# A change to a kernel

A Trainium2 kernel in raw Bass. Each change is traced through the code before it is run; then its result is given, and at the end why.

## The inputs

From the reference program:

~~~python
D_MODEL = 2048
BATCH = 1
SEQ = 256
DEPTH = 2
CHUNK = 64
Q_BLOCK = 128
EPS = 1e-6
M_HEADS = 4
M_DQK = 128
M_DV = 256
F_HEADS = 8
F_DH = 128
G_HEADS = 4
G_DK = 256
G_DV = 512
G_RANK = 16
G_TAU = 16.0
D_FF = 5632
CONV_W = 3
N_EVEN = (DEPTH + 1) // 2
N_ODD = DEPTH // 2
EVEN_SIZES = (M_HEADS * M_DQK, M_HEADS * M_DQK, M_HEADS * M_DV, M_HEADS * M_DV, 2 * M_HEADS,
              F_HEADS * F_DH, F_HEADS * F_DH, F_HEADS * F_DH, F_HEADS)
EVEN_IN = sum(EVEN_SIZES)
EVEN_OUT = M_HEADS * M_DV + F_HEADS * F_DH
ODD_SIZES = (G_HEADS * G_DK, G_HEADS * G_DK, G_HEADS * G_DV, G_HEADS * G_DV, G_RANK)
ODD_IN = sum(ODD_SIZES)
ODD_OUT = G_HEADS * G_DV
kernel_name = "hybrid_mlstm_fox_gla_convffn_block"
_drawn_inputs = setup_inputs
def setup_inputs(seed: int = 0) -> dict:
    key = jax.random.key(seed)
    ks = jax.random.split(key, 24)
    nrm = jax.random.normal
    d = D_MODEL
    x = nrm(ks[0], (BATCH, SEQ, d), jnp.float32)
    c = nrm(ks[1], (BATCH, d), jnp.float32)
    ada_w = nrm(ks[2], (DEPTH, d, 6 * d), jnp.float32) * (0.5 * d ** -0.5)
    ada_b = 0.02 * nrm(ks[3], (DEPTH, 6 * d), jnp.float32)
    norm_w = 1.0 + 0.05 * nrm(ks[4], (DEPTH, 4, d), jnp.float32)
    even_in_w = nrm(ks[5], (N_EVEN, d, EVEN_IN), jnp.float32) * d ** -0.5
    i_b = 0.1 * nrm(ks[6], (N_EVEN, M_HEADS), jnp.float32)
    f_b = jnp.linspace(3.0, 6.0, M_HEADS)[None, :] + 0.1 * nrm(ks[7], (N_EVEN, M_HEADS), jnp.float32)
    m_gate_b = jnp.concatenate([i_b, f_b], axis=-1)
    m_norm_w = 1.0 + 0.05 * nrm(ks[8], (N_EVEN, M_HEADS * M_DV), jnp.float32)
    fox_f_b = jnp.linspace(1.0, 4.0, F_HEADS)[None, :] + 0.1 * nrm(ks[9], (N_EVEN, F_HEADS), jnp.float32)
    even_out_w = nrm(ks[10], (N_EVEN, EVEN_OUT, d), jnp.float32) * EVEN_OUT ** -0.5
    odd_in_w = nrm(ks[11], (N_ODD, d, ODD_IN), jnp.float32) * d ** -0.5
    gla_a_w2 = nrm(ks[12], (N_ODD, G_RANK, G_HEADS * G_DK), jnp.float32) * G_RANK ** -0.5
    gla_a_b = 0.1 * nrm(ks[13], (N_ODD, G_HEADS * G_DK), jnp.float32)
    gla_norm_w = 1.0 + 0.05 * nrm(ks[14], (N_ODD, G_HEADS * G_DV), jnp.float32)
    odd_out_w = nrm(ks[15], (N_ODD, ODD_OUT, d), jnp.float32) * ODD_OUT ** -0.5
    ffn_in_w = nrm(ks[16], (DEPTH, d, 2 * D_FF), jnp.float32) * d ** -0.5
    ffn_conv_w = nrm(ks[17], (DEPTH, CONV_W, 1, 2 * D_FF), jnp.float32) * CONV_W ** -0.5
    ffn_conv_b = 0.02 * nrm(ks[18], (DEPTH, 2 * D_FF), jnp.float32)
    ffn_out_w = nrm(ks[19], (DEPTH, D_FF, d), jnp.float32) * D_FF ** -0.5
    return {"x": x, "c": c, "ada_w": ada_w, "ada_b": ada_b, "norm_w": norm_w,
            "even_in_w": even_in_w, "m_gate_b": m_gate_b, "m_norm_w": m_norm_w,
            "fox_f_b": fox_f_b, "even_out_w": even_out_w, "odd_in_w": odd_in_w,
            "gla_a_w2": gla_a_w2, "gla_a_b": gla_a_b, "gla_norm_w": gla_norm_w,
            "odd_out_w": odd_out_w, "ffn_in_w": ffn_in_w, "ffn_conv_w": ffn_conv_w,
            "ffn_conv_b": ffn_conv_b, "ffn_out_w": ffn_out_w}
def setup_inputs(seed=0):
    import zlib
    import numpy as np
    out = dict(_drawn_inputs(seed))
    spreads = {}
    factors = {'m_norm_w': 4.709, 'gla_a_b': 3.974, 'gla_norm_w': 3.87, 'ffn_conv_b': 3.638}
    for name, (base, spread) in spreads.items():
        noise = np.random.default_rng([zlib.crc32(name.encode()), seed]).standard_normal(out[name].shape)
        drawn = base * np.exp(spread * noise) if base else spread * noise
        out[name] = jnp.asarray(drawn.astype(out[name].dtype))
    for name, factor in factors.items():
        out[name] = (out[name] * factor).astype(out[name].dtype)
    return out
~~~

## The kernel

This version passes the check below. Parts that the changes do not touch are left out, as marked.

~~~python
from contextlib import ExitStack
import numpy as np
import concourse.bass as bass
from concourse import mybir
F32 = mybir.dt.float32
F32R = mybir.dt.float32r
U8 = mybir.dt.uint8
ALU = mybir.AluOpType
ACT = mybir.ActivationFunctionType
AX_X = mybir.AxisListType.X
P = 128
T = 256
TB = T // P
D = 2048
DK = D // P
EPS = 1e-6
LAYERS = 2
M_HEADS, M_DQK, M_DV = 4, 128, 256
F_HEADS, F_DH = 8, 128
G_HEADS, G_DK, G_DV, G_RANK, G_TAU = 4, 256, 512, 16, 16.0
D_FF = 5632
CONV_W = 3
GATES = 16
UNIT = DK * P
RAW_SLOTS, SPLIT_SLOTS = 4, 2
PIECE = 1024
PIECES = D // P * (D // PIECE)
SECTIONS = 6 * LAYERS
HEAD_SLOTS = 8
HEAD_USES = DK // RAW_SLOTS
FF_GROUPS = (16, 16, 12)
LEVELS = 8
NEG = -1e30
class Phase:
    def __init__(self, kind, layer, bodies, units, ada, group=0, dest=0, side=None, side0=0, ring=(0, 1)):
        self.kind, self.layer, self.bodies, self.units, self.ada = kind, layer, bodies, units, ada
        self.group, self.dest, self.side, self.side0 = group, dest, side, side0
        self.per_body = sum(ada)
        self.k_units = len(range(0, FF_GROUPS[group], 4)) if kind == "ff_down" else 4
# ... lines 40 to 45 stand in the diff
    def place(self, n, t, a, pairs):
        self.n0, self.t0, self.a0, self.pairs = n, t, a, pairs
        self.end = n + self.bodies * self.units
        self.a_end = a + self.bodies * self.per_body
        self.closes = self.per_body > 0 and self.a_end % PIECES == 0
        pairs += 2 * self.bodies if self.kind == "ff_up" else 0
        return self.end, t + self.bodies * self.tiles, self.a_end, pairs
    def token_unit(self, j):
        if self.kind == "mixed" and j < 8:
            return j % 2, tail(self)[0][j // 2], j < 2, j >= 6
        tile, g = divmod(j, self.k_units)
        return tile, g, g == 0, g == self.k_units - 1
    def straight(self, i):
        first = self.a0 + i * self.per_body
        return (i < self.head or i >= self.bodies - self.peel
                or any(a % PIECES in (0, PIECES - 1) for a in range(first, first + self.per_body)))
PAIR, EARLY, ROWS, GAMMA, STORED, HEADS, ADA_SLOTS = (0, 1), (0, 1, 2, 3), 6, 4, (3, 7), (8, 9), 10
MQ, MK, MO, FQ, FK = 0, 4, 8, 16, 24
GQ, GK, GR = 0, 8, 16
def plan():
    no = (0,) * 4
# ... lines 67 to 86 stand in the diff
    state = (0, 0, 2 * PIECES, 0)
    for ph in phases:
        state = ph.place(*state)
        starts_gla = ph.side == "gla" and ph.side0 == 0
        ph.head = int(starts_gla or ph.sums or ph.norms or ph.kind in ("ff_up", "ff_down"))
        if ph.per_body % 2:
            ph.head = ph.bodies
        if ph.side == "mlstm" or (ph.side == "gla" and ph.kind == "columns"):
            ph.peel = 1
    assert state[2] == SECTIONS * PIECES
    return phases, state[0]
def late_gamma(ph):
    return (8, 9, 13) if ph.kind == "mixed" else (7, 8, 10)
def tail(ph):
    return ((2, 3, 0, 1), (0, 1), MO, ACT.Sigmoid) if ph.layer == 0 else \
        ((0, 1, 2, 3), (0, 1, 2, 3), GR, ACT.Silu)
PHASES, UNITS = plan()
CHUNKS = D // 512
UPDATES = TB * CHUNKS
X_STEPS = 2 * UPDATES
X_PIECES = ((0, 0, 1024), (0, 1024, 1024), (1, 0, 1024), (1, 1024, 512), (1, 1536, 512))
OUT_PIECES = ((0, 0, 1024), (0, 1024, 512), (0, 1536, 512), (1, 0, 1024), (1, 1024, 512), (1, 1536, 512))
OUT_EARLY, OUT_BETWEEN = 1, 2
S_Y, S_X = 16, 24
SCALAR_SCALES = tuple(range(1, 8))
S_R, S_RHO, S_EPS, S_WARM = 64, 66, 68, 69
S_DOT, S_GAMMA, S_TOTAL, S_SQUARES, S_STEP = 0, 8, 72, 76, 78
PAUSE = next(ph for ph in PHASES if ph.side == "gla").a0
FIRST = 2 * PIECES
OPENS = {(5, ROWS), (6, GAMMA), (7, GAMMA + 1), (11, ROWS), (13, GAMMA), (16, 8), (16, 9),
         (16, 0), (16, 1)} | {(1, k) for k in EARLY}
def piece_plan():
    slots, uses, follows, opened = {}, {}, {}, {}
    last, count = {}, [0] * ADA_SLOTS
    for n, ph in enumerate(PHASES):
        assert ph.per_body % len(ph.ring) == 0 or ph.bodies == 1 or ph.side == "mlstm"
        for a in range(ph.a0, ph.a_end):
            slot = ph.ring[(a - ph.a0) % len(ph.ring)]
# ... lines 125 to 149 left out
V_AT = 32 * T
REGION = V_AT + TB * D
OWN = {("ff_up", None): 8, ("columns", "fox"): 2, ("values", "fox"): 4, ("columns", "mlstm"): 12,
       ("values", "gla"): 8, ("columns", "gla"): 8, ("values", None): 2}
# ... lines 154 to 168 left out
        self.base, self.per, self.extra = self.at, per, 0
# ... lines 170 to 179 left out
        ph.now = at
# ... lines 181 to 195 left out
def program(nc, w_dram, head_dram, ada_dram, c_dram, vec_dram, x_dram, ident_dram, causal_dram, blocks_dram, w2_dram, row_dram,
            out_dram):
    with ExitStack() as ctx:
# ... lines 199 to 213 left out
        hi = sb("hi", [P, SPLIT_SLOTS, UNIT], F32R)
        lo = sb("lo", [P, SPLIT_SLOTS, UNIT], F32R)
        piece = sb("piece", [P, len(PAIR), PIECE])
# ... lines 217 to 230 left out
        yt = split2(yf)
        values = split2(region[:, V_AT:REGION])
# ... lines 233 to 249 left out
        gate_t1 = region[0:GATES, MO * T:(MO + 1) * T]
        gate_t2 = region[0:GATES, (MO + 1) * T:(MO + 2) * T]
# ... lines 252 to 254 left out
        def fox_part(k, a, b):
            return region[:, (MO + 4 * k + a) * T:(MO + 4 * k + b) * T]
# ... lines 257 to 287 left out
        def key_decays(b, tb):
# ... lines 289 to 294 left out
            at_ = first.offset + P // 2 - 1
            return bass.AP(first.tensor, at_, [list(first.ap[0]), [P, 2], [-b, n], [-1, b]])
        def halves(ap, b, right):
            return ap.rearrange("p (n two c) -> p n two c", two=2, c=b)[:, :, right, :]
        bank = [ctx.enter_context(nc.psum_tensor(f"bank{k}", [P, 512], F32)) for k in range(8)]
# ... lines 300 to 307 left out
        s_unit = sem("unit_done")
        s_evac = sem("tile_evacuated")
        s_piece = [sem(f"piece_ready{j}") for j in range(ADA_SLOTS)]
        s_head = [sem(f"head_piece_ready{j}") for j in range(HEAD_SLOTS)]
        s_mac = sem("piece_summed")
# ... lines 313 to 333 left out
        s_yt = sem("y_first_tokens_ready")
# ... lines 335 to 374 left out
        def unit(ph, i, j):
            return ph.n0 + i * ph.units + j
        def fox_pair(ph, i, j):
            return ph.side0 + (i if ph.units == 4 else j // 4), j % 4
        @block.sync
        def _(sp):
# ... lines 381 to 404 left out
            for n in range(RAW_SLOTS):
                sp.wait_ge(s_slab, DK - RAW_SLOTS + n + 1)
                load_unit(n, n)
                if n == 1:
                    for slot in EARLY[0:2]:
# ... lines 410 to 415 left out
            for slot in EARLY[2:4]:
# ... lines 417 to 419 left out
            def open_slots(number, ph, j):
                if number == 5 and j == 0:
                    sp.wait_ge(s["mlstm_scores_ready"], M_HEADS)
                    load_piece(OPENED[5, ROWS], ROWS)
                if number == 6 and j == 0:
                    sp.wait_ge(s_yg, CHUNKS + 1)
                    sp.wait_ge(s_ysq, UPDATES)
                    load_piece(OPENED[6, GAMMA], GAMMA)
                if number == 7 and j == 0:
                    load_piece(OPENED[7, GAMMA + 1], GAMMA + 1)
                if number == 11 and j == 0:
                    sp.wait_ge(s_evac, 2 + ph.t0)
                    load_piece(OPENED[11, ROWS], ROWS)
                if number == 13 and j == 0:
                    sp.wait_ge(s_yg, 2 * (CHUNKS + 1))
                    sp.wait_ge(s_ysq, 2 * UPDATES)
                    load_piece(OPENED[13, GAMMA], GAMMA)
                if number == 15 and j == 7:
                    sp.wait_ge(s["gla_level_product"], 2 * (LEVELS + 1))
                    for slot in HEADS:
# ... lines 440 to 444 left out
            for number, ph in enumerate(PHASES):
                def body(i, ph=ph, number=number):
                    ahead = piece_ahead(ph, ph.now)
                    k = 0
                    for j in range(ph.units):
                        n = unit(ph, i, j)
                        if not isinstance(n, int) or n + RAW_SLOTS + 1 < UNITS:
                            sp.wait_ge(s_lo, RAW_SLOTS + n + 2)
                            load_unit(n + RAW_SLOTS + 1, (ph.n0 + j + 1) % RAW_SLOTS)
                        if first_body(i):
                            open_slots(number, ph, j)
                        for _ in range(ph.ada[j]):
                            a = ph.a0 + i * ph.per_body + k
                            if ahead[k] > 0:
                                sp.wait_ge(s_mac, a + 1)
                                load_piece(a + ahead[k], ph.ring[k % len(ph.ring)])
                            k += 1
                if ph.kind == "gates" and ph.layer == 1:
                    sp.wait_ge(s["mlstm_stored"], 2 + M_HEADS)
                    sp.wait_ge(s_mac, last_use(ROWS, PAUSE) + 1)
# ... lines 465 to 476 left out
        def _(sc):
            def split(n, slot, raw_slot, uses):
                sc.wait_ge(s_raw[raw_slot], 16 * uses)
                sc.wait_ge(s_unit, n + 1)
                sc.activation(hi[:, slot, :], raw[:, raw_slot, :], ACT.Copy).then_inc(s_hi, 1)
            def split_in_halves(n, slot, raw_slot, uses):
                sc.wait_ge(s_raw[raw_slot], 16 * uses)
                sc.wait_ge(s_unit, n + 1)
                sc.activation(hi[:, slot, 0:UNIT // 2], raw[:, raw_slot, 0:UNIT // 2], ACT.Copy).then_inc(s_hi_half, 1)
                sc.activation(hi[:, slot, UNIT // 2:], raw[:, raw_slot, UNIT // 2:], ACT.Copy).then_inc(s_hi, 1)
            def split_next(ph, i, j):
                m = ph.n0 + j + 1
                if isinstance(i, int) and unit(ph, i, j) + 1 >= UNITS:
                    return
                if ph.sums and j == ph.units - 1:
                    split_in_halves(ph.end, m % SPLIT_SLOTS, m % RAW_SLOTS, HEAD_USES + m // RAW_SLOTS + 1)
                    return
                split(unit(ph, i, j) + 1, m % SPLIT_SLOTS, m % RAW_SLOTS,
                      HEAD_USES + m // RAW_SLOTS + i * (ph.units // RAW_SLOTS) + 1)
            means = Tally(s_mean)
            def root(at_, scale=1.0, bias=0.0):
                sc.wait_ge(s_mean, means.step())
                sc.activation(at_, at_, ACT.Sqrt, bias=bias, scale=scale).then_inc(s_root, 1)
# ... lines 500 to 505 left out
            def pre_norm(ph):
                q = 2 * ph.layer + int(ph.kind == "ff_up")
                sh = 6 * ph.layer + 3 * int(ph.kind == "ff_up")
                def normed(to, kt, ps):
                    return sc.activation(to, ps, ACT.Identity, bias=mod[:, sh, kt:kt + 1], scale=alpha[:, kt:kt + 1])
# ... lines 511 to 515 left out
                def high(p):
                    sc.wait_ge(s_na, len(SCALAR_SCALES) * (q - 1) + SCALAR_SCALES.index(p) + 1)
                    sc.activation(act[:, 2 * p:2 * p + 2, 0:T], normed_pair(p), ACT.Copy).then_inc(s_hh, 1)
# ... lines 519 to 526 left out
            def square_y(ph, chunk):
                m = 2 * ph.layer + int(ph.kind == "ff_down")
                for tb in range(TB):
                    if tb == 0:
                        sc.wait_ge(s_yt, (CHUNKS - 1) * m + chunk + 1)
                    else:
                        sc.wait_ge(s_evac, 2 + ph.t0 + chunk + 1)
# ... lines 534 to 537 left out
                    sc.activation(junk[:, tb * 512:(tb + 1) * 512], yt[:, tb, chunk * 512:(chunk + 1) * 512], ACT.Square,
                                  accum_out=stat[:, col:col + 1]).then_inc(s_ysq, 1)
            def square_last(ph, tb):
                m = 2 * ph.layer + int(ph.kind == "ff_down")
                if ph.kind == "ff_down":
                    sc.wait_ge(s_late, TB * ph.layer + tb + 1)
                    of = last_sum(tb)
                else:
                    sc.wait_ge(s_yg, (CHUNKS + 1) * m + CHUNKS + tb)
                    of = bank[2 * ((ph.t0 + ph.tiles - 1) % 2) + tb][:, :]
# ... lines 548 to 551 left out
            def square_by_gamma(ph, chunk, blocks_of=range(TB)):
                m = 2 * ph.layer + int(ph.kind == "ff_down")
                for tb in blocks_of:
# ... lines 555 to 559 left out
                    sc.activation(bank[5 + tb][:, :], yt[:, tb, chunk * 512:(chunk + 1) * 512], ACT.Square,
                                  accum_out=stat[:, col:col + 1]).then_inc(s_gsq, 1)
            def gamma_row_dmas(ph, j):
                m = 2 * ph.layer + int(ph.kind == "ff_down")
# ... lines 564 to 566 left out
                if j == 5:
                    if ph.kind == "mixed":
# ... lines 569 to 573 left out
            def gate_ln():
                sc.wait_ge(s_evac, 2 + 1)
# ... lines 576 to 584 left out
            def before_split(ph, i, j):
                if ph.side == "fox":
                    pair, r = fox_pair(ph, i, j)
                    if r == 0:
                        sc.wait_ge(s_hea, 4)
                        sc.wait_ge(s["gate_columns_ready"], 1)
                        for k in range(2):
                            sc.activation(fox_q(k), u_tile(FQ + 2 * pair + k), ACT.Copy,
                                          scale=float(F_DH) ** -0.5).then_inc(s["fox_queries_staged"], 1)
                if ph.side == "gla" and j == 0:
                    h = ph.side0 + i
# ... lines 596 to 600 left out
                    def in_order(to, of):
                        sc.activation(by_block(to, 0), by_block(of, 0), ACT.Copy)
                        return sc.activation(by_block(to, 1), backwards(by_block(of, 1)), ACT.Copy)
                    in_order(g_q, region[:, bass.ds(GQ * T + h * 2 * T, 2 * T)])
                    sc.activation(g_k, region[:, bass.ds(GK * T + h * 2 * T, 2 * T)], ACT.Copy)
# ... lines 606 to 618 left out
            def normed(l_, at_, who, done):
                sc.wait_ge(s[who + "_inverse_ready"], done)
                for tb in range(TB):
                    i_ = sc.activation(l_[:, tb, 0:seen(tb)], l_[:, tb, 0:seen(tb)], ACT.Copy, scale=column(at_ + tb))
                i_.then_inc(s[who + "_weights_ready"], 1)
            def after_split(ph, i, j):
                if ph.side == "fox":
                    pair, r = fox_pair(ph, i, j)
                    for k in range(2):
# ... lines 628 to 635 left out
                        if r == 2:
                            normed(fox_l(k), 4 * k + 2, "fox", done)
                        if r == 3:
                            sc.wait_ge(s["fox_transposed"], done)
                            sc.activation(fox_l(k)[:, 0, :], bank[4 + k][:, 0:T], ACT.Copy)
                            sc.activation(fox_l(k)[:, 1, P:T], bank[4 + k][:, T + P:2 * T], ACT.Copy)\
                              .then_inc(s["fox_weights_staged"], 1)
                if ph.side == "mlstm":
                    for of, k, step in mlstm_steps(i, j):
                        done = 2 * of + k + 1
                        if step == 0:
                            sc.wait_ge(s["fox_stored"], 2 + F_HEADS)
                            sc.wait_ge(s["mlstm_stored"], done)
                            sc.activation(m_q(k), u_tile(MQ + 2 * of + k), ACT.Copy,
# ... lines 650 to 660 left out
                        if step == 2:
                            sc.wait_ge(s["mlstm_transposed"], done)
                            sc.activation(m_l(k)[:, 0, :], bank[4 + 2 * k][:, 0:T], ACT.Copy)
                            sc.activation(m_l(k)[:, 1, P:T], bank[4 + 2 * k][:, T + P:2 * T], ACT.Copy)\
# ... lines 665 to 687 left out
                if ph.side == "gla":
                    h = ph.side0 + i
# ... lines 690 to 710 left out
            def to_act(c):
                sc.activation(act[:, 4 * c:4 * c + 4, 0:T], y[:, 4 * c:4 * c + 4, :], ACT.Copy)\
                  .then_inc(s["gated_hi_ready"], 1)
            def gate_function(ph, c):
                _, gated, gate0, func = tail(ph)
                sc.wait_ge(s_evac, 2 + ph.t0 - (0 if c == gated[-1] else 4))
                at_ = region[:, (gate0 + 4 * c) * T:(gate0 + 4 * c + 4) * T]
                sc.activation(at_, at_, func).then_inc(s["output_gate_ready"], 1)
# ... lines 719 to 721 left out
            def gate_tail(ph):
                if ph.layer == 0:
                    gate_function(ph, 0)
                    sc.wait_ge(s_unit, SPLIT_SLOTS + ph.n0)
# ... lines 726 to 731 left out
                else:
                    for c in range(3):
                        gate_function(ph, c)
                    sc.wait_ge(s_unit, SPLIT_SLOTS + ph.n0)
# ... lines 736 to 751 left out
            def head():
# ... lines 753 to 755 left out
                x_root(0)
                sc.wait_ge(s_in["x1"], 16)
                sc.activation(yt[:, 1, 0:D // 2], x[:, 1, 0:D // 2], ACT.Square,
                              accum_out=stat[:, S_X + 2:S_X + 3]).then_inc(s_xsq, 1)
                x_root(1)
                for b in range(0, 8, 2):
                    sc.wait_ge(s_xt, b + 1)
                    sc.activation(y[:, 2 * b:2 * b + 2, :], split2(bank[b][:, :]), ACT.Copy).then_inc(s_xta, 1)
                for kt in range(DK):
                    b = kt // 2
                    if b % 2 == 0:
                        sc.wait_ge(s_xta, b // 2 + 1)
                    else:
                        sc.wait_ge(s_xtv, b // 2 + 1)
                    sc.wait_ge(s_hmod, kt + 1)
                    sc.activation(y[:, kt, :], y[:, kt, :], ACT.Identity, bias=mod[:, 0, kt:kt + 1],
                                  scale=alpha[:, kt:kt + 1]).then_inc(s_hn, 1)
                    sc.wait_ge(s_hn, kt + 1)
                    sc.activation(act[:, kt, 0:T], y[:, kt, :], ACT.Copy).then_inc(s_hhi, 1)
                for b in range(0, 8, 2):
                    if b == 4:
                        split(0, 0, 0, HEAD_USES + 1)
                    sc.wait_ge(s_hbank, b + 1)
                    at = (FQ + 2 * b) * T
                    sc.activation(region[:, at:at + 2 * T], bank[b][:, :], ACT.Copy).then_inc(s_hea, 1)
            head()
            def gelu(ph, q, slot):
                sc.wait_ge(s_evac, 2 + ph.t0 + 2 * q + 2)
                sc.wait_ge(s_mul, ph.pairs + q + 1)
                sc.activation(gelu_g[:, slot, :], conv_g[:, slot, :], ACT.Gelu_apprx_tanh).then_inc(s_gelu, 1)
            def copy_half(ph, i, j):
                sc.wait_ge(s_unit, SPLIT_SLOTS + unit(ph, i, j) + 1)
                sc.wait_ge(s_evac, 2 + ph.t0 + 4 * i + j)
                sc.activation(ff_half, bank[2 * ((ph.t0 + j) % 2)][:, T:2 * T], ACT.Copy).then_inc(s_half, 1)
# ... lines 790 to 795 stand in the diff
                    x_root(0, TB)
                    split_next(ph, 0, 0)
                    pre_norm(ph)
                if ph.kind == "mixed":
                    gate_tail(ph)
                def body(i, ph=ph):
                    for j in range(ph.units):
                        before_split(ph, i, j)
                        if ph.kind == "ff_up" and ph.layer == 0 and not (first_body(i) and j == 0):
                            if j == 0:
                                copy_half(ph, i - 1, ph.units - 1)
                            else:
# ... lines 808 to 813 stand in the diff
                        if ph.kind == "ff_down" and first_body(i) and j == 0:
                            gelu(last_up, 2 * last_up.bodies - 1, 1)
                            to_mid(last_up, 2 * last_up.bodies - 1, 1)
                        if ph.kind == "ff_up" and not (first_body(i) and j < 2):
                            q = 2 * i + (j // 2 - 1)
                            (gelu if j % 2 == 0 else to_mid)(ph, q, (j // 2 + 1) % 2)
                        if ph.kind == "mixed" and first_body(i):
                            gate_work(ph, j)
                        if ph.sums and first_body(i):
                            gamma_row_dmas(ph, j)
                        if ph.sums and ph is not PHASES[-1] and j - 1 in late_gamma(ph):
                            square_by_gamma(ph, late_gamma(ph).index(j - 1))
                        if ph.sums:
                            if ph.kind == "ff_down" and j == 1:
                                sc.activation(stat[:, S_WARM:S_WARM + 1], stat[:, S_EPS:S_EPS + 1], ACT.Sqrt)
                            if j > 0 and ph.token_unit(j - 1)[3]:
                                square_y(ph, ph.tiles * i + ph.token_unit(j - 1)[0])
                            elif j == 0 and i > 0:
                                square_y(ph, ph.tiles * i - 1)
                if ph.kind == "ff_up" and ph.group > 0:
                    sc.wait_ge(s_unit, SPLIT_SLOTS + ph.n0)
                repeat(sc, ph, body)
                if ph.kind == "ff_up" and ph.layer == 0:
                    copy_half(ph, ph.bodies - 1, ph.units - 1)
                last_up = ph
                if ph.sums:
                    for tb in range(TB):
                        square_last(ph, tb)
                        if ph is PHASES[-1]:
                            token_root(S_R + tb, 1)
                        else:
                            square_by_gamma(ph, CHUNKS - 1, (tb,))
                    if ph is not PHASES[-1]:
                        token_root(S_R, TB)
        @block.gpsimd
        def _(gp):
# ... lines 850 to 852 left out
            for ph in PHASES:
                if ph.kind == "values" and ph.layer == 0 and ph.side is None:
                    gp.wait_ge(s_evac, 2 + ph.t0 + ph.tiles)
                    gp.wait_ge(s["gate_columns_ready"], 1)
                    with gp.Fori(0, F_HEADS // 2) as i:
                        gp.wait_ge(s["fox_attended"], 2 * (i + 1))
                        for k in range(2):
                            gp.tensor_copy(fox_v(k), values[:, :, bass.ds(M_HEADS * M_DV + 2 * P * i + P * k, P)])\
                              .then_inc(s["fox_values_staged"], 1)
                if ph.side == "mlstm":
                    gp.wait_ge(s_evac, 2 + ph.t0)
                    gp.wait_ge(s["fox_stored"], 2 + F_HEADS)
                    with gp.Fori(0, M_HEADS // 2) as i:
                        for k in range(2):
                            gp.wait_ge(s["mlstm_squares_summed"], 2 * i + k + 1)
                            gp.tensor_copy(m_v(k), values[:, :, bass.ds(512 * i + 256 * k, 256)])\
                              .then_inc(s["mlstm_values_staged"], 1)
                if ph.side == "gla" and ph.side0 == 0:
                    def stage_values(h, ph=ph):
                        gp.wait_ge(s_evac, 2 + ph.t0 + h + 1)
                        if not first_body(h):
                            gp.wait_ge(s["gla_squares_summed"], h)
                        gp.tensor_copy(g_v, values[:, :, bass.ds(h * G_DV, G_DV)]).then_inc(s["gla_values_staged"], 1)
# ... lines 876 to 879 left out
        def _(ve):
# ... lines 881 to 888 left out
            def split_in_halves(ph, slot, raw_slot):
                half = UNIT // 2
                ve.wait_ge(s_hi_half, 2 * ph.layer + int(ph.kind == "ff_down") + 1)
# ... lines 892 to 895 left out
            def split_next(ph, i, j):
                m = ph.n0 + j + 1
                if isinstance(i, int) and unit(ph, i, j) + 1 >= UNITS:
                    return
                if ph.sums and j == ph.units - 1:
                    split_in_halves(ph, m % SPLIT_SLOTS, m % RAW_SLOTS)
                    return
                split(unit(ph, i, j) + 1, m % SPLIT_SLOTS, m % RAW_SLOTS)
            def summed(src, half, at_):
                return ve.scalar_tensor_tensor(out=src, in0=src, scalar=1.0, in1=cond[:, half * PIECE:(half + 1) * PIECE],
                                               op0=ALU.mult, op1=ALU.mult, accum_out=part[:, bass.ds(at_, 1)])
# ... lines 907 to 933 left out
            def square_x(tb, half):
                at, col = slice(half * D // 2, (half + 1) * D // 2), S_X + 2 * tb + half
                ve.wait_ge(s_in[f"x{tb}"], 16)
                ve.tensor_tensor_reduce(yt[:, tb, at], x[:, tb, at], x[:, tb, at], 1.0, 0.0, ALU.mult, ALU.add,
# ... lines 938 to 943 left out
            def x_update(chunk, tb, first=0, last=512):
                at = slice(chunk * 512 + first, chunk * 512 + last)
                ve.scalar_tensor_tensor(out=x[:, tb, at], in0=yt[:, tb, at], scalar=stat[:, S_R + tb:S_R + tb + 1],
# ... lines 947 to 980 left out
            def gamma_to_rows(ph):
                m = 2 * ph.layer + int(ph.kind == "ff_down")
                ve.wait_ge(s_gt, m + 1)
                ve.tensor_copy(gamma_rows, bank[4][0:DK, 0:P]).then_inc(s_rows, 1)
            def by_gamma(ph, chunk):
                m = 2 * ph.layer + int(ph.kind == "ff_down")
                at = slice(chunk * 512, (chunk + 1) * 512)
# ... lines 988 to 990 left out
                ve.tensor_tensor(yt[:, :, at], yt[:, :, at], gamma_row[:, at].unsqueeze(1).broadcast_to([P, TB, 512]),
                                 ALU.mult).then_inc(s_yg, 1)
            def last_by_gamma(ph, tb):
                m = 2 * ph.layer + int(ph.kind == "ff_down")
                at = slice(D - 512, D)
                of = bank[2 * ((ph.t0 + ph.tiles - 1) % 2) + tb][:, :]
                if tb == 0:
                    ve.wait_ge(s_first, m + 1)
                else:
                    ve.wait_ge(s_unit, SPLIT_SLOTS + ph.end)
                if ph.kind == "ff_down":
                    ve.tensor_tensor(last_sum(tb), yt[:, tb, at], of, ALU.add).then_inc(s_late, 1)
                    ve.wait_ge(s_late, TB * ph.layer + tb + 1)
                    of = last_sum(tb)
                ve.tensor_tensor(yt[:, tb, at], of, gamma_row[:, at], ALU.mult).then_inc(s_yg, 1)
            def dot_x(ph, chunk, tb):
                m = 2 * ph.layer + int(ph.kind == "ff_down")
                ve.wait_ge(s_yg, (CHUNKS + 1) * m + chunk + 1 + (tb if chunk == CHUNKS - 1 else 0))
                at, col = slice(chunk * 512, (chunk + 1) * 512), S_DOT + CHUNKS * tb + chunk
                ve.tensor_tensor_reduce(dot_junk, yt[:, tb, at], x[:, tb, at], 2.0, 0.0, ALU.mult, ALU.add,
# ... lines 1011 to 1019 left out
            def sum_of_new_squares():
                for tb in range(TB):
                    i_ = ve.scalar_tensor_tensor(out=column(S_STEP, tb), in0=column(S_TOTAL + TB, tb), scalar=column(S_R, tb),
                                                 in1=column(S_TOTAL, tb), op0=ALU.mult, op1=ALU.add)
                    if tb == 0:
                        i_.then_inc(s_evac, 1)
# ... lines 1026 to 1036 left out
            def post_norm(ph, between):
                m = 2 * ph.layer + int(ph.kind == "ff_down")
# ... lines 1039 to 1052 left out
            def output(ph):
                m = 2 * ph.layer + int(ph.kind == "ff_down")
                def updated(first, last):
                    for tb, at, size in OUT_PIECES[first:last]:
                        x_at = x[:, tb, at:at + size]
                        ve.scalar_tensor_tensor(out=x_at, in0=yt[:, tb, at:at + size], scalar=column(S_R, tb), in1=x_at,
# ... lines 1059 to 1075 left out
            def mid_low(ph, q, slot):
                ve.wait_ge(s_mh, ph.pairs + q + 1)
                at_ = bass.ds(q, 1)
                ve.tensor_tensor(flat(mid[:, at_, T:2 * T]), ff_m[:, slot, :], flat(mid[:, at_, 0:T].bitcast(F32)),
# ... lines 1080 to 1093 left out
            def before_split(ph, i, j):
                if ph.side == "fox":
# ... lines 1096 to 1103 left out
                if ph.side == "mlstm":
# ... lines 1105 to 1112 left out
                if ph.side == "gla":
                    h = ph.side0 + i
# ... lines 1115 to 1126 left out
            def inverted(at_):
                return ve.reciprocal(stat[:, at_:at_ + 2], stat[:, at_:at_ + 2])
            def normed(l_, at_):
                inverted(at_).then_inc(s_v, own.tick())
                mine()
                for tb in range(TB):
                    i_ = ve.tensor_scalar(l_[:, tb, 0:seen(tb)], l_[:, tb, 0:seen(tb)], stat[:, at_ + tb:at_ + tb + 1], None,
                                          ALU.mult)
                return i_
            def masked_max(l_, bank_, at_, least):
                for tb in range(TB):
                    i_ = ve.tensor_tensor_reduce(l_[:, tb, 0:seen(tb)], bank_[:, tb * T:tb * T + seen(tb)],
                                                 causal[:, tb, 0:seen(tb)], 1.0, least, ALU.add, ALU.max,
                                                 stat[:, at_ + tb:at_ + tb + 1])
# ... lines 1141 to 1184 left out
            def after_split(ph, i, j):
                if ph.side == "fox":
# ... lines 1187 to 1195 left out
                if ph.side == "mlstm":
# ... lines 1197 to 1214 left out
                if ph.side == "gla":
                    h = ph.side0 + i
# ... lines 1217 to 1270 left out
            def after_evac(ph, i, j):
                if ph.side == "fox":
# ... lines 1273 to 1278 left out
                if ph.side == "mlstm":
# ... lines 1280 to 1345 left out
            ve.sem_inc(s_evac, 2)
# ... lines 1347 to 1403 left out
            for ph in PHASES:
                if ph.norms:
                    pre_norm(ph)
                if ph.side == "fox" and ph.side0 == 0:
# ... lines 1408 to 1410 left out
                if ph.kind == "mixed":
                    gate_tail(ph)
                if ph.kind == "ff_down" and ph.sums:
# ... lines 1414 to 1416 left out
                def body(i, ph=ph):
                    k = 0
                    def sum_piece(k):
                        a = ph.a0 + i * ph.per_body + k
                        first = isinstance(a, int) and a % PIECES == 0
                        if first and (k > 0 or ph.side == "mlstm" or not first_body(i)):
                            close_section(a // PIECES - 1)
                        at_ = ph.a0 + ph.now * ph.per_body + k
                        slot, per = SLOT[at_], ph.per_body // len(ph.ring)
                        ve.wait_ge(s_piece[slot], 16 * (USE[at_] - ph.now * per + i * per + 1))
                        start_ = (ph.a0 + ph.now * ph.per_body + k) % (2 * PIECES) - ph.now * ph.per_body
                        summed(pieces[slot], at_ % 2, start_ + i * ph.per_body).then_inc(s_mac, 1)
                    for j in range(ph.units):
                        before_split(ph, i, j)
                        if not (ph.norms and first_body(i) and j == 0):
                            split_next(ph, i, j)
                        after_split(ph, i, j)
                        if ph.kind == "values" and ph.layer == 0 and ph.side is None and j == 1:
                            gate_rows_ready()
                        if ph.kind == "ff_up" and not (first_body(i) and j < 2):
                            q = 2 * i + (j // 2 - 1)
                            (ff_product if j % 2 == 0 else mid_low)(ph, q, (j // 2 + 1) % 2)
                        if ph.kind == "ff_down" and first_body(i) and j == 0:
                            ff_product(last_up, 2 * last_up.bodies - 1, 1)
                            mid_low(last_up, 2 * last_up.bodies - 1, 1)
                        if ph.kind == "mixed" and first_body(i):
                            gate_work(ph, j)
                            if j == 0:
                                gate_weight(ph.layer, 0)
                        if ph.sums:
                            if j == (2 if ph.kind == "mixed" else 3):
                                gamma_to_rows(ph)
                            if j in late_gamma(ph):
                                by_gamma(ph, late_gamma(ph).index(j))
                        if ph.kind == "columns" and ph.side == "gla" and i == ph.bodies - 1 and j == ph.units - 1:
                            mixer = PHASES[PHASES.index(ph) + 1]
                            gate(mixer, 0)
                            gate(mixer, 1)
                        if ph.ada[j] > 0:
                            sum_piece(k)
                        n = unit(ph, i, j)
                        tile, _, _, complete = ph.token_unit(j) if ph.tokens else (j, 0, True, True)
                        tile_no = ph.t0 + tile
                        tile_ps = bank[2 * (tile_no % 2)][:, 0:T]
# ... lines 1461 to 1469 stand in the diff
                                if ph.kind == "values":
                                    i_ = ve.tensor_copy(values[:, tb, at_], tok_ps)
                                elif ph.kind == "ff_down" and ph.group > 0:
                                    i_ = ve.tensor_tensor(yt[:, tb, at_], yt[:, tb, at_], tok_ps, ALU.add)
                                else:
                                    i_ = ve.tensor_copy(yt[:, tb, at_], tok_ps)
                                if ph.sums and tb == 0:
                                    i_.then_inc(s_yt, 1)
                            i_.then_inc(s_evac, 1)
                        elif ph.kind == "gates":
                            bias = vec[0:GATES, V_GATEB:V_GATEB + 1] if ph.layer == 0 else 0.0
                            ve.tensor_scalar(gates[:, :], tile_ps[0:GATES], bias, None, ALU.add).then_inc(s_evac, 1)
                        elif ph.kind == "columns" and ph.layer == 0:
                            ve.tensor_copy(region[:, bass.ds((ph.dest + ph.units * i + j) * T, T)], tile_ps)\
                              .then_inc(s_evac, 1)
                        elif ph.kind == "columns":
                            ve.tensor_reduce(region[:, bass.ds((ph.dest + ph.units * i + j) * T, T)], tile_parts, AX_X,
                                             ALU.add).then_inc(s_evac, 1)
                        elif ph.kind == "ff_up":
                            slot, is_g = j // 2, j % 2
                            out_ = (conv_g if is_g else conv_a)[:, slot, :]
                            ch = V_CONV + (ph.layer * FF_TILES + 2 * sum(FF_GROUPS[:ph.group]) + j) * (CONV_W + 1)
                            ch = ch + i * ph.units * (CONV_W + 1)
                            if not is_g:
                                ve.wait_ge(s_mul, (ph.pairs + slot + 1) + 2 * i)
                            tile_sum = ff_sum
                            ve.wait_ge(s_evac, 2 + ph.t0 + i * ph.tiles + tile)
                            if ph.layer == 0:
                                ve.wait_ge(s_half, 2 * ph.pairs + 4 * i + j + 1)
                                ve.tensor_tensor(ff_sum, tile_ps, ff_half, ALU.add).then_inc(s_v, own.tick())
                            else:
                                ve.tensor_reduce(ff_sum, tile_parts, AX_X, ALU.add).then_inc(s_v, own.tick())
                            mine()
                            ve.tensor_scalar(out_, tile_sum, vec[:, bass.ds(ch + 2, 1)], vec[:, bass.ds(ch + 3, 1)],
# ... lines 1504 to 1509 left out
                            ve.scalar_tensor_tensor(out=out_[:, 2:T], in0=tile_sum[:, 0:T - 2],
                                                    scalar=vec[:, bass.ds(ch, 1)], in1=out_[:, 2:T],
                                                    op0=ALU.mult, op1=ALU.add).then_inc(s_evac, 1)
                        after_evac(ph, i, j)
                        if ph.sums and ph is not PHASES[-1] and j in late_gamma(ph):
# ... lines 1515 to 1520 left out
                if ph.kind == "ff_down" and ph.sums and ph is not PHASES[-1]:
                    per += TB * (CHUNKS - 1)
                if ph.kind in ("mixed", "columns") and ph.side in (None, "mlstm"):
# ... lines 1524 to 1535 left out
                def between(ph=ph):
                    if ph.closes and ph.side != "fox":
                        close_section(ph.a_end // PIECES - 1)
                    if ph.sums and ph is not PHASES[-1]:
                        norm_weight(*((ph.layer, 1) if ph.kind == "mixed" else (ph.layer + 1, 0)))
                if ph is PHASES[-1]:
                    output(ph)
                elif ph.sums:
# ... lines 1544 to 1547 left out
        def _(pe):
            def turned(to, kt, tb):
                return pe.matmul(to[:, tb * P:(tb + 1) * P], x[:, tb, kt * P:(kt + 1) * P], diag[:, tb, :],
# ... lines 1551 to 1579 left out
            def keep_busy(q):
                for k in range(4):
# ... lines 1582 to 1585 left out
                    elif k == 3:
                        pe.wait_ge(s_evac, 2 + ph_t0(q))
                    for _ in range((7, 3, 3, 4)[k]):
                        pe.matmul(bank[7][:, 0:P], ident[:, :], ident[:, :], start=True, stop=True)
            def ph_t0(q):
                return [ph.t0 for ph in PHASES if ph.norms][q - 1]
# ... lines 1592 to 1611 left out
            def row_products(to, k, closes):
                for tb in range(TB):
                    pe.matmul(to[:, tb * T:tb * T + seen(tb)], ones[:, 0:P], row(k, seen(tb), P), start=tb == 0,
# ... lines 1615 to 1686 left out
            def decay_work(ph, i, j):
                if j == 0:
                    pe.wait_ge(s["loaded_a_w2"], 16)
                    pe.wait_ge(s_evac, 2 + ph.t0)
# ... lines 1691 to 1696 left out
            def gla_midway(ph, i, j):
                h = ph.side0 + i
# ... lines 1699 to 1703 left out
            def gla_work(ph, i, j):
                h = ph.side0 + i
# ... lines 1706 to 1726 left out
            pe.sem_inc(s_unit, SPLIT_SLOTS)
# ... lines 1728 to 1731 left out
            for ph in PHASES:
# ... lines 1733 to 1741 left out
                if ph.side == "fox" and ph.side0 == 0:
# ... lines 1743 to 1747 left out
                def columns(ph, i, j, slot):
                    pe.wait_ge(s_evac, ph.t0 + i * ph.tiles + j + 1)
                    both = bank[2 * ((ph.t0 + j) % 2)][:, :]
# ... lines 1751 to 1772 left out
                def tokens(ph, i, j, slot):
                    tile, group, opens, closes = ph.token_unit(j)
                    tile_no = ph.t0 + tile
                    src = mid if ph.kind == "ff_down" else act
                    if opens:
                        pe.wait_ge(s_evac, ph.t0 + i * ph.tiles + tile + 1)
                    if ph.kind == "mixed" and first_body(i) and tile == 0:
                        pe.wait_ge(s["gated_lo_ready"], 4 * ph.layer + j // 2 + 1)
                    by_blocks = ph.sums and j == ph.units - 1
                    order = [(q, tb) for tb in range(TB) for q in range(4)] if by_blocks else \
                        [(q, tb) for q in range(4) for tb in range(TB)]
                    for q, tb in order:
                        kt = 4 * group + q
                        if tb == 0 and ph.kind == "ff_down" and first_body(i) and tile == 0:
                            pe.wait_ge(s_mid, ph.pairs - FF_GROUPS[ph.group] + kt + 1)
# ... lines 1788 to 1799 left out
                def body(i, ph=ph):
                    for j in range(ph.units):
                        slot = (ph.n0 + j) % SPLIT_SLOTS
                        pe.wait_ge(s_lo, RAW_SLOTS + unit(ph, i, j) + 1)
                        (tokens if ph.tokens else columns)(ph, i, j, slot).then_inc(s_unit, 1)
                        if ph.side is not None:
                            {"fox": fox_work, "mlstm": mlstm_work, "decay": decay_work, "gla": gla_work}[ph.side](ph, i, j)
                        if ph.kind == "mixed" and ph.layer == 0 and j == 0:
                            mlstm_sums(M_HEADS)
                        if ph.kind == "mixed" and ph.layer == 1 and j == 1:
                            gla_sums(G_HEADS)
                        if ph.sums and j == 1:
                            pe.wait_ge(s_gamma, 2 * ph.layer + int(ph.kind == "ff_down") + 1)
# ... lines 1813 to 1824 left out
def kernel(x, c, ada_w, ada_b, norm_w, even_in_w, m_gate_b, m_norm_w, fox_f_b, even_out_w, odd_in_w, gla_a_w2,
# ... lines 1826 to 1834 left out
    parts = [[("gates", (3072, 3080), (6152, 6160)), ("values", (5128, 6152)),
              ("columns", (0, 512), (512, 1024)), ("values", (1024, 2048)), ("columns", (2048, 3072))],
             [("gates", (6144, 6160)), ("columns", (0, 1024), (1024, 2048)), ("values", (2048, 4096)),
              ("columns", (4096, 6144))]]
    units = np.zeros((UNITS, P, UNIT), np.float32)
    n = 0
    for layer in range(LAYERS):
        w = (even, odd)[layer]
        for kind, *spans in parts[layer]:
# ... lines 1844 to 1847 left out
            elif kind == "columns":
                for k in range(0, cols.shape[1], P):
                    units[n] = columns_unit(cols, slice(k, k + P))
# ... lines 1851 to 1857 left out
        mixer = next(ph for ph in PHASES if ph.kind == "mixed" and ph.layer == layer)
        for i in range(mixer.bodies):
            for j in range(mixer.units):
                chunk, group = mixer.token_unit(j)[0:2]
                units[n] = rows[mixer.tiles * i + chunk, group]
                n += 1
        first = 0
        for tiles in FF_GROUPS:
            for k in range(first, first + tiles):
                for part in range(2):
                    at = part * D_FF + k * P
                    units[n] = columns_unit(ffn_in_w[layer], slice(at, at + P))
                    n += 1
            got = row_units(ffn_out_w[layer][first * P:(first + tiles) * P]).reshape(-1, P, UNIT)
            units[n:n + len(got)] = got
            n += len(got)
            first += tiles
# ... lines 1875 to 1894 left out
    for tb in range(TB):
# ... lines 1896 to 1924 left out
~~~

## The check

Each version is built for the chip and then run in the instruction-level simulator with its race detector on. The run must end, and the outputs must be finite and agree with the reference within bounds. A version can fail by a data race, a semaphore race, a deadlock, NaN or inf, wrong values, a read of memory that it has not written, or a refusal by the build. The simulator fills memory that was never written with NaN and refuses most reads of bytes that still belong to an earlier tile.

## Change 1, to the kernel above

~~~diff
--- before.py
+++ after.py
@@ -40,6 +40,9 @@
         self.tokens = kind in ("values", "mixed", "ff_down")
         self.tiles = units // self.k_units if self.tokens else units
         self.sums = kind == "mixed" or (kind == "ff_down" and group == len(FF_GROUPS) - 1)
+        self.scalar_out = self.tiles - 1 if self.tokens and layer == 0 and kind != "ff_down" else 0
+        if kind == "mixed" or (kind == "ff_down" and layer == 0 and group == 0):
+            self.scalar_out = self.tiles - 1
         self.norms = (kind == "gates" and layer == 1) or (kind == "ff_up" and group == 0)
         self.ring = ring
         self.peel = self.head = 0
@@ -67,20 +70,20 @@
     phases = [Phase("gates", 0, 1, 1, (0,)),
               Phase("values", 0, 1, 8, (2, 2, 2, 2, 3, 2, 2, 2), dest=M_HEADS * M_DV, ring=EARLY),
               Phase("columns", 0, 2, 4, (3,) * 4, dest=MQ, side="fox", ring=EARLY),
-              Phase("values", 0, 1, 8, (3, 2) * 4, side="fox", side0=2, ring=EARLY),
-              Phase("columns", 0, 2, 4, (2,) * 4, dest=MO, side="mlstm"),
-              Phase("mixed", 0, 1, 16, (0, 0, 0, 1, 1, 2, 2, 2, 1, 1, 3, 2, 2, 1, 1, 0), ring=(0, 1, ROWS)),
+              Phase("values", 0, 1, 8, (3, 2, 3, 2, 3, 2, 3, 3), side="fox", side0=2, ring=EARLY),
+              Phase("columns", 0, 2, 4, (2, 2, 2, 1), dest=MO, side="mlstm"),
+              Phase("mixed", 0, 1, 16, (0, 0, 0, 1, 2, 2, 2, 2, 1, 1, 2, 3, 2, 1, 1, 0), ring=(0, 1, ROWS)),
               Phase("ff_up", 0, 8, 4, (1, 1, 1, 0), 0, ring=(0, 1, GAMMA)),
-              Phase("ff_down", 0, 1, 16, (2, 2, 2, 2, 2, 3, 2, 2, 2, 3, 2, 2, 2, 2, 2, 2), 0, ring=(0, 1, GAMMA, GAMMA + 1)),
+              Phase("ff_down", 0, 1, 16, (2, 2, 2, 2, 3, 2, 2, 2, 3, 2, 2, 2, 3, 2, 2, 2), 0, ring=(0, 1, GAMMA, GAMMA + 1)),
               Phase("ff_up", 0, 8, 4, (1, 1, 1, 0), 1, ring=(0, 1, GAMMA)),
-              Phase("ff_down", 0, 1, 16, (2, 3, 2, 2, 2, 3, 2, 2, 2, 3, 2, 2, 2, 3, 2, 2), 1, ring=(0, 1, GAMMA, GAMMA + 1)),
+              Phase("ff_down", 0, 1, 16, (2, 2, 2, 2, 2, 3, 2, 2, 2, 2, 2, 2, 2, 2, 2, 2), 1, ring=(0, 1, GAMMA, GAMMA + 1)),
               Phase("ff_up", 0, 6, 4, (1, 1, 1, 0), 2, ring=(0, 1, GAMMA)),
               Phase("ff_down", 0, 1, 12, (2, 2, 2, 2, 2, 1, 1, 0, 0, 1, 1, 0), 2, ring=(0, 1, ROWS)),
               Phase("gates", 1, 1, 1, (0,)),
               Phase("columns", 1, 4, 4, (2, 1, 2, 1), dest=GQ, side="decay", ring=(0, 1, GAMMA)),
               Phase("values", 1, 2, 8, (0,) * 8, side="gla"),
               Phase("columns", 1, 2, 8, (0,) * 8, dest=GR, side="gla", side0=2),
-              Phase("mixed", 1, 1, 16, (1, 0, 2, 0, 1, 1, 2, 2, 0, 1, 2, 2, 2, 1, 1, 0), ring=HEADS + (0, 1)),
+              Phase("mixed", 1, 1, 16, (0, 0, 1, 0, 1, 2, 2, 2, 1, 1, 3, 2, 3, 1, 1, 0), ring=HEADS + (0, 1)),
               Phase("ff_up", 1, 8, 4, no, 0), Phase("ff_down", 1, 1, 16, (1,) * 16, 0),
               Phase("ff_up", 1, 8, 4, no, 1), Phase("ff_down", 1, 1, 16, (1,) * 16, 1),
               Phase("ff_up", 1, 6, 4, no, 2), Phase("ff_down", 1, 1, 12, no * 3, 2)]
@@ -790,6 +793,16 @@
             def to_mid(ph, q, slot):
                 sc.wait_ge(s_mul, ph.pairs + q + 3)
                 sc.activation(flat(mid[:, bass.ds(q, 1), 0:T]), ff_m[:, slot, :], ACT.Copy).then_inc(s_mh, 1)
+            def take_out(ph, j):
+                tile = ph.token_unit(j)[0]
+                sc.wait_ge(s_unit, SPLIT_SLOTS + ph.n0 + j + 1)
+                at_ = slice(ph.dest + tile * 512, ph.dest + (tile + 1) * 512)
+                for tb in range(TB):
+                    to = values if ph.kind == "values" else yt
+                    i_ = sc.activation(to[:, tb, at_], bank[2 * ((ph.t0 + tile) % 2) + tb][:, :], ACT.Copy)
+                    if ph.sums and tb == 0:
+                        i_.then_inc(s_yt, 1)
+                i_.then_inc(s_evac, 1)
             for ph in PHASES:
                 if ph.norms:
                     q = 2 * ph.layer + int(ph.kind == "ff_up")
@@ -808,6 +821,8 @@
                                 copy_half(ph, i, j - 1)
                         if not (ph.norms and first_body(i) and j == 0):
                             split_next(ph, i, j)
+                        if j > 0 and ph.tokens and ph.token_unit(j - 1)[3] and ph.token_unit(j - 1)[0] < ph.scalar_out:
+                            take_out(ph, j - 1)
                         after_split(ph, i, j)
                         if ph.kind == "values" and ph.layer == 0 and ph.side is None and j == 0:
                             gate_ln()
@@ -1461,9 +1476,13 @@
                         tile_parts = bank[2 * (tile_no % 2)][:, :].rearrange("p (b t) -> p t b", b=2)
                         if ph.sums and j == ph.units - 1:
                             continue
+                        if ph.tokens and tile < ph.scalar_out:
+                            complete = False
                         if complete:
                             ve.wait_ge(s_unit, SPLIT_SLOTS + n + 1)
                         if ph.tokens and complete:
+                            if ph.scalar_out:
+                                ve.wait_ge(s_evac, 2 + ph.t0 + tile)
                             at_ = bass.ds(ph.dest + (i * ph.tiles + tile) * 512, 512)
                             for tb in range(TB):
                                 tok_ps = bank[2 * (tile_no % 2) + tb][:, :]
~~~

### Trace

1. The hunks, in order.
 - `Phase.__init__`: new `scalar_out`. It is 1 for the layer-0 `values` phases, 3 for both `mixed` phases and for layer-0 `ff_down` group 0, and 0 elsewhere.
 - `plan`: new ada counts for the second `values`, `columns`/mlstm, `mixed` 0, `ff_down` 0/0, `ff_down` 0/1 and `mixed` 1. These touch `piece` slots, `s_piece` and `s_mac`.
 - `take_out`: ScalarE copies banks 0..3 to `values` or `yt`, and increments `s_yt` and `s_evac`.
 - The scalar body calls `take_out(ph, j - 1)`.
 - The vector body skips these tiles and waits on `s_evac` for its remaining tile.

2. Piece totals. `values`/fox goes from 20 to 21, mlstm from 2*8 = 16 to 2*7 = 14, and `mixed` 0 from 19 to 20, so 55 becomes 55. `ff_down` 0/0 goes from 34 to 35, 0/1 from 36 to 33, and `mixed` 1 from 18 to 20, so 88 becomes 88. The whole plan is 17+24+55+24+35+24+33+18+14+24+20+16+16 = 320. With the 64 head pieces it is 384 = 12*32. `assert state[2] == SECTIONS * PIECES` holds.

3. Operands of `take_out`. ScalarE may read PSUM and write SBUF. Each bank gives [128, 512] F32, the same shape as the `values` or `yt` slice. `ph.dest` is M_HEADS*M_DV = 1024 for the first `values` phase, so tile 0 covers 1024..1535. It is 0 for the other phases. These are the ranges the vector copy used for one-body phases.

4. Can the ScalarE increment of `s_evac` overtake VectorE's increment for tile `t0 - 1`? PE's `s_evac >= ph.t0 + tile + 1` leaves one earlier tile open, and `take_out` waits only on `s_unit`. Take `values`/fox, tile 0, called at j = 4 after unit n0+3. That unit needed `s_lo` for n0+3. VectorE splits that unit in its own j = 2 trip, after it issued the evacuation of n0-1 in the previous phase. The Trainium skill gives VectorE a strict FIFO, and each evacuation waits on its unit. The count is therefore in order. The same chain covers `mixed` and `ff_down`.

5. The hand-over to VectorE's last tile. For `values` (two tiles) VectorE reaches tile 1 at j = 7 and waits for `s_evac >= 2 + t0 + 1`, which is ScalarE's increment from its j = 4 trip. ScalarE's j = 4 `take_out` needs unit 3 only, so there is no cycle here. For `ff_down` group 0, tile 3 waits for 2+t0+3, after three ScalarE increments. For `mixed`, tile 3 ends at j = 15 and takes `continue`.

6. `s_yt` in `mixed`. ScalarE gives it at tiles 0, 1 and 2, three per phase, which agrees with `(CHUNKS - 1) * m + chunk + 1` in `square_y`. At j = 4, `take_out` comes before `square_y(ph, 0)`, which waits for `s_yt` and for 2+t0+1. In layer-0 group 2 `ff_down`, `scalar_out` is 0 and VectorE still gives `s_yt`. Group 1 adds to the ScalarE-written `yt`. PE opened its tiles only behind `s_evac`, so that read is ordered.

7. Now the mlstm ada counts, (2, 2, 2, 1), with `ring` the default PAIR = (0, 1) and `bodies` = 2. `per_body` was 8, a multiple of 2, and is now 7. Does the build stop? `assert ph.per_body % len(ph.ring) == 0 or ph.bodies == 1 or ph.side == "mlstm"` lets it through. `if ph.per_body % 2: ph.head = ph.bodies` makes both bodies straight.
 The first piece is a0 = 64+17+24+21 = 126. The plan gives `slot = ph.ring[(a - ph.a0) % len(ph.ring)]`:
 body 0: 126..132 in slots 0,1,0,1,0,1,0
 body 1: 133..139 in slots 1,0,1,0,1,0,1.

8. Does the reader follow the plan? In `sum_piece`, `SLOT[at_]` with `at_ = a0 + now*7 + k` gives slot 1 for 133, slot 0 for 134 and slot 1 for 135. `per = 7 // 2 = 3`, and with now = i the two terms cancel, leaving `USE[at_] + 1`. `at_ % 2` and `start_` use `now` as well. VectorE is consistent with the plan.

9. Does the loader follow it? In the sync body `k = 0` restarts in each body, and the call is `load_piece(a + ahead[k], ph.ring[k % len(ph.ring)])`.
 Body 0: k=0 puts 128 in slot 0; k=5 (a = 131) puts 133 in slot 1; k=6 (a = 132) puts 134 in slot 0. All match.
 Body 1, k=0: a = 133 lies in slot 1 and its successor in that slot is 135. The call puts 135 in `ring[0]` = slot 0. The plan and `SLOT[135]` say slot 1.
 Body 1, k=1: a = 134, so 136 goes to slot 1, while the plan says slot 0.
 With 8 per body, (8+k) % 2 equalled k % 2, so the shortcut was right before. `piece_ahead` and the inside of `load_piece` are left out. The printed calls `load_piece(OPENED[5, ROWS], ROWS)` show that the second argument names the destination slot.

10. What orders the load of 135 into slot 0? Its only wait is `sp.wait_ge(s_mac, a + 1)` = 134, which means piece 133 is summed. Piece 134 was loaded into slot 0 behind `s_mac >= 133`. VectorE sums it only after 133, as the sum that raises `s_mac` to 135. So 135's DMA can write slot 0 while `summed(pieces[0], ...)` for 134 still has to read it or is reading it. It is not ordered behind 134's own DMA write either: the Trainium skill orders two DMAs by the first one's completion semaphore, and `s_mac >= 134` is reached before VectorE's wait on `s_piece[0]` for 134.

11. Semaphore side. Both DMAs raise `s_piece[0]`, so VectorE's wait for 134 can be met by a mixture of their increments. VectorE's wait for 135 on `s_piece[1]` gets its count from the load of 136, whose bytes then stand in slot 1. If run on, the modulation sums would be wrong. The overlapping access to slot 0 comes before that.

12. The other rings. `values`/fox has 21 pieces over 4 slots but one body, so k equals a - a0. The same holds for `mixed` (20 over 3 and over 4) and `ff_down` (35 and 33 over 4). `ff_up` has 3 over 3, and decay 6 over 3. Only mlstm breaks.

13. Weighing. The ScalarE evacuation closes on `s_lo`, `s_unit` and `s_evac`. The fault is the odd seven-piece mlstm body: in its second trip sync writes piece 135 into the slot that holds 134, with no wait on 134's sum or load. The semaphore mixture and the wrong sums come from the same misplaced load. The conflicting write to slot 0 is met first, so a data race is forecast; the hidden body of `load_piece` is the main remaining doubt.

Verdict before the run: it fails with a data race (chance of passing: 18 in 100).

### Result

The version failed with a data race.

~~~text
RaceCondition: Single-core race (core 0)
WRITE(piece) without proper synchronization with prior op WRITE(piece) that updates piece_ready0 to 352, but this WRITE only waited on piece_ready0 >= 336. Both are SDMA packets (numbered per (queue, engine) ring, over the whole run, in the order their producers registered them): prior is packets on HWDGE queue of SP (qSPDynamicHW) engines 0,1,2,3,4,5,6,7,8,9,10,11,12,13,14,15 (#192 on engine 0); current is packets on HWDGE queue of SP (qSPDynamicHW) engines 0,1,2,3,4,5,6,7,8,9,10,11,12,13,14,15 (#194 on engine 0): same ring (engine 0), but no packet from #192 up to (not including) #194 carrie [cut]
Prior Instruction I-415 :  SP DMACopy wait:S[piece_summed]>=133 out=[dt.float32@piece_set:[[2048, 128], [1, 1024]]] in=[dt.float32@ada_pieces_set+17563648:[[1024, 128], [1, 1024]]] queue=qSPDynamicHW mode=Copy oob_is_err=True cce_op=AluOpType.bypass single_packet=False ant_dge_precooked=True  update:S[piece_ready0]+=16
Current Instruction I-419 :  SP DMACopy wait:S[piece_summed]>=134 out=[dt.float32@piece_set:[[2048, 128], [1, 1024]]] in=[dt.float32@ada_pieces_set+17694720:[[1024, 128], [1, 1024]]] queue=qSPDynamicHW mode=Copy oob_is_err=True cce_op=AluOpType.bypass single_packet=False ant_dge_precooked=True  update:S[piece_ready0]+=16
~~~

## Trying a fix

Step 9 found the wrong slot and step 10 the missing order. I-415 (wait 133) writes piece 134, ending piece_ready0 at 352; I-419 (wait 134) writes piece 135 at the same place, covered only to 336. The message is cut after "carrie".

~~~diff
--- before.py
+++ after.py
@@ -461,5 +461,5 @@
                             if ahead[k] > 0:
                                 sp.wait_ge(s_mac, a + 1)
-                                load_piece(a + ahead[k], ph.ring[k % len(ph.ring)])
+                                load_piece(a + ahead[k], ph.ring[(ph.now * ph.per_body + k) % len(ph.ring)])
                             k += 1
                 if ph.kind == "gates" and ph.layer == 1:
~~~

With now = 1 the index starts at 7, so 135 goes to slot 1 and 136 to slot 0, as `SLOT` says. Bodies whose count divides by the ring keep their slots, and no count or space changes. The fix relies on `ph.now` being the body number, as `sum_piece` does. The first fault may still hide a race in the ScalarE evacuation, since the waits of `by_gamma` are left out; that is the larger risk. Chance of passing: 69 in 100.

The patched version passed the check.

The run confirms the cure: the detector accepts the seven-piece bodies once the loader's slot counts from the phase start. The patch adds no wait and gives up no part of the change. No other printed call indexes a ring by `k` alone. Of the code that sets `ph.now` only the line `ph.now = at` is printed, so that it gives the body number rests on left-out lines and on this run. The race that the forecast feared in the ScalarE evacuation did not appear in this check; the patched version was not run on a chip.

## Why change 1 failed

The deciding rule is that loader and plan must agree on the slot; it comes from the code. The ordering rule comes from the message and the Trainium skill's DMA page. Before the change the mlstm body took eight pieces, so `(8 + k) % 2 == k % 2` and the restarted `k` gave the planned slot. A chip would be harmed: piece 134 may be overwritten before it is summed, and 135 is not in the slot from which VectorE reads it.

The trace in hindsight. Steps 9 and 10 decided it, and they hold. Step 6 is wrong about the trip in `mixed`: `token_unit` interleaves tiles 0 and 1 over the first eight units and closes tile 0 at j = 6, so its `take_out` and `square_y(ph, 0)` come at j = 7, not j = 4. Their order within the trip is as step 6 says, and the fault does not depend on it. The recount of the plan agrees: 320 pieces after the first 64, a0 = 126, body 1 from 133. The doubt about the left-out `load_piece` and `piece_ahead` is settled by the two source offsets and the shared `piece_ready0`. Step 11's mixed increments and wrong sums were not reached; the patched version keeps seven pieces per body and passes, since the loader's slots now follow the plan. The ScalarE evacuation of steps 4 to 6 stays in the patched version.

To carry over. When a change alters how many items a repeated body takes from a ring, check every place that picks a slot: an index that restarts in each body agrees with one counted from the phase start only if the count per body is a multiple of the ring length.
